# A change to a kernel

A Trainium2 kernel in Tile. Each change is traced through the code before it is run; then its result is given, and at the end why.

## The inputs

From the reference program:

~~~python
D_MODEL = 1024
BATCH = 1
SEQ = 512
DEPTH = 2
GRID_W = 64
CTX_LEN = 256
HEAD_DIM = 64
A_HEADS = 6
A_KV = 2
B_HEADS = 4
B_QK_DIM = HEAD_DIM // 2
C_HEADS = 6
C_KV = 2
MIX_WIDTH = (A_HEADS + B_HEADS + C_HEADS) * HEAD_DIM
IN_WIDTHS = (A_HEADS * HEAD_DIM, A_KV * HEAD_DIM, A_KV * HEAD_DIM,
             B_HEADS * HEAD_DIM, B_HEADS * HEAD_DIM, B_HEADS * HEAD_DIM,
             C_HEADS * HEAD_DIM, C_KV * HEAD_DIM, C_KV * HEAD_DIM)
IN_WIDTH = sum(IN_WIDTHS)
D_FF = -(-(8 * D_MODEL) // (3 * 256)) * 256
WINDOW = 128
Q_BLOCK = 128
ROPE_THETA = 10000.0
EPS = 1e-6
NEG_INF = -1e30
kernel_name = 'hybrid_parallel_heads_dit_block'
_drawn_inputs = setup_inputs
def setup_inputs(seed: int = 0) -> dict:
    key = jax.random.key(seed)
    ks = jax.random.split(key, 24)
    D = D_MODEL
    def nrm(k, shape, scale):
        return jax.random.normal(k, shape, jnp.float32) * scale
    return {
        'x': nrm(ks[0], (BATCH, SEQ, D), 1.0),
        'c': nrm(ks[1], (BATCH, D), 1.0),
        'ctx': nrm(ks[2], (BATCH, CTX_LEN, D), 1.0),
        'c_ctx': nrm(ks[3], (D,), 1.0),
        'w_ada': nrm(ks[4], (DEPTH, D, 6 * D), 0.5 * D ** -0.5),
        'b_ada': nrm(ks[5], (DEPTH, 6 * D), 0.02),
        'g_attn': 1.0 + nrm(ks[6], (DEPTH, D), 0.05),
        'g_ffn': 1.0 + nrm(ks[7], (DEPTH, D), 0.05),
        'w_in': nrm(ks[8], (DEPTH, D, IN_WIDTH), D ** -0.5),
        'g_q': 1.0 + nrm(ks[9], (DEPTH, HEAD_DIM), 0.05),
        'g_k': 1.0 + nrm(ks[10], (DEPTH, HEAD_DIM), 0.05),
        'lam_q1': nrm(ks[11], (DEPTH, B_QK_DIM), 0.1),
        'lam_k1': nrm(ks[12], (DEPTH, B_QK_DIM), 0.1),
        'lam_q2': nrm(ks[13], (DEPTH, B_QK_DIM), 0.1),
        'lam_k2': nrm(ks[14], (DEPTH, B_QK_DIM), 0.1),
        'g_subln': 1.0 + nrm(ks[15], (DEPTH, HEAD_DIM), 0.05),
        'sink_logit': nrm(ks[16], (DEPTH, C_HEADS), 0.5),
        'w_out': nrm(ks[17], (DEPTH, MIX_WIDTH, D), MIX_WIDTH ** -0.5),
        'w_ff1': nrm(ks[18], (DEPTH, D, D_FF), D ** -0.5),
        'w_ff3': nrm(ks[19], (DEPTH, D, D_FF), D ** -0.5),
        'w_ff2': nrm(ks[20], (DEPTH, D_FF, D), D_FF ** -0.5),
        'g_final': 1.0 + nrm(ks[21], (D,), 0.05),
    }
def setup_inputs(seed=0):
    import zlib
    import numpy as np
    out = dict(_drawn_inputs(seed))
    spreads = {}
    factors = {'g_attn': 7.139,
     'g_q': 8.0,
     'g_k': 8.0,
     'lam_q1': 5.791,
     'lam_k1': 8.0,
     'lam_q2': 8.0,
     'lam_k2': 8.0,
     'g_subln': 6.975,
     'sink_logit': 8.0}
    for name, (base, spread) in spreads.items():
        noise = np.random.default_rng([zlib.crc32(name.encode()), seed]).standard_normal(out[name].shape)
        drawn = base * np.exp(spread * noise) if base else spread * noise
        out[name] = jnp.asarray(drawn.astype(out[name].dtype))
    for name, factor in factors.items():
        out[name] = (out[name] * factor).astype(out[name].dtype)
    return out
~~~

## The kernel

This version passes the check below. Parts that the changes do not touch are left out, as marked.

~~~python
# ... lines 1 to 3 stand in the diff
import concourse.bass as bass
import concourse.tile as tile
from concourse import mybir
from concourse._compat import with_exitstack
F32 = mybir.dt.float32
F32R = mybir.dt.float32r
AF = mybir.ActivationFunctionType
ALU = mybir.AluOpType
AX = mybir.AxisListType
PSUM = bass.MemoryType.PSUM
DRAM = bass.MemoryType.DRAM
D = 1024
KT = 8
SEQ = 512
CTX = 256
NX = 4
NC = 2
DFF = 2816
FT = DFF // 128
EPS = 1e-6
MASKED = -1e30
# ... lines 25 to 30 stand in the diff
    tc: tile.TileContext,
    x, c, ctx_in, c_ctx, w_ada, b_ada, g_attn, g_ffn, w_in, g_q, g_k,
    lam_q1, lam_k1, lam_q2, lam_k2, g_subln, sink_logit, w_out, w_ff1, w_ff3, w_ff2, g_final,
    k_ident, k_mask, k_ones, k_ropeA, k_ropeB,
# ... lines 35 to 45 stand in the diff
    cnt = [0]
    def nm(s):
# ... lines 48 to 62 stand in the diff
        return cp.tile([128] + list(shape), dt, tag=name, name=name)
    prow = C([128], "prow")
    sp.dma_start(prow[0:8], c.rearrange("b (k p) -> (b k) p", p=128))
    sp.dma_start(prow[8:16], c_ctx.rearrange("(k p) -> k p", p=128))
    ident = C([128], "ident")
    sp.dma_start(ident, k_ident)
    sp.dma_start(prow[16:32], g_attn.rearrange("l (k p) -> (l k) p", p=128))
    sp.dma_start(prow[32:48], g_ffn.rearrange("l (k p) -> (l k) p", p=128))
    for h in range(2):
        sp.dma_start(prow[48:50, 64 * h:64 * h + 64], g_subln)
    brow = C([512], "brow")
    sp.dma_start(brow[0:24], b_ada.rearrange("l (j n) -> (l j) n", n=512))
    pcol = C([50], "pcol")
# ... lines 76 to 78 left out
    cstat = C([KT, 32], "cstat")
# ... lines 80 to 82 left out
    mhalf = C([8], "mhalf")
    pool.memset(mhalf, -0.5)
    gscr = dr.tile([2, 2, 2, 1024], F32, tag="gscr", name="gscr")
    def ada_block(l, blk):
        ps = [PT() for _ in range(4)]
        for kt in range(KT):
            ws = []
            for a in range(2):
                w = U([1024], name="wa")
                c0 = blk * 2048 + a * 1024
                sp.dma_start(w, w_ada[l, kt * 128:kt * 128 + 128, c0:c0 + 1024])
                ws.append(w)
            for g in range(4):
                pe.matmul(ps[g][32 * g:32 * g + 32, :], lhsT=cstat[:, kt, :],
                          rhs=ws[g // 2][:, (g % 2) * 512:(g % 2) * 512 + 512], start=(kt == 0), stop=False)
        for g in range(4):
            j = l * 12 + blk * 4 + g
            pe.matmul(ps[g][32 * g:32 * g + 32, :], lhsT=ident[0:24, j:j + 1].to_broadcast([24, 32]),
# ... lines 101 to 113 stand in the diff
        sc = C([2, 4, 2], "sc" + tag)
        sh = C([2, 4, 2], "sh" + tag)
        for a in range(2):
            dve.scalar_tensor_tensor(
                sc[:, a], qc[:, :, a, :], 1.0,
                gcol[:, 4 * a:4 * a + 4].rearrange("p (j o) -> p j o", o=1).to_broadcast([128, 4, 2]),
                op0=ALU.add, op1=ALU.mult)
            dve.tensor_copy(sh[:, a], qs[:, :, a, :])
        return sc.rearrange("p a j r -> p (a j) r"), sh.rearrange("p a j r -> p (a j) r")
    def gate_write(l, w, R, g0):
        for a in range(2):
            g = g0 + a
# ... lines 126 to 132 stand in the diff
        q = ada_cols(ada_block(l, 0))
        mods[l, 0] = norm_coefs(q[:, :, 0:2, :], q[:, :, 2:4, :], pcol[:, 16 + 8 * l:24 + 8 * l], f"a{l}")
    def ada_rest(l):
        R1 = ada_block(l, 1)
        q1 = ada_cols(R1)
        gate_write(l, 0, R1, 0)
        R2 = ada_block(l, 2)
# ... lines 140 to 142 left out
    def split_w(load, shape):
        st = U(shape, name="ws")
        load(st)
        hi = U(shape, F32R, name="wh")
        act.copy(hi, st)
        lo = U(shape, F32R, name="wl")
        dve.tensor_tensor(lo, st, f(hi), ALU.subtract)
        return hi, lo
    def row_rstd(xt, junk):
        ss = tiny(1)
        act.activation(junk, xt, AF.Square, accum_out=ss)
        ms = tiny(1)
        dve.tensor_scalar(ms, ss, 1.0 / D, EPS, op0=ALU.mult, op1=ALU.add)
        rs = tiny(1)
        pool.tensor_tensor(rs, ms, mhalf[:, 0:1], ALU.pow)
        return rs
    def new_hT():
        hx = [[U([2, 512], F32R, name="hx") for _ in range(2)] for _ in range(4)]
        hc = [[U([4, 256], F32R, name="hc") for _ in range(2)] for _ in range(2)]
        return hx, hc
    def norm_tile(xt, i, r, coef, hT):
# ... lines 164 to 166 left out
        rs = row_rstd(xt, xn)
        dve.tensor_scalar_mul(xn, xt, rs)
        t2 = U([8, 128], name="t2")
        for hf in range(2):
# ... lines 171 to 174 left out
            for j in range(4):
                kt = 4 * hf + j
                dve.tensor_scalar(t2[:, kt, :], t[:, 128 * j:128 * j + 128], sc[:, kt, r:r + 1], sh[:, kt, r:r + 1],
                                  op0=ALU.mult, op1=ALU.add)
# ... lines 179 to 181 left out
            parts = [(hc[a], t2[:, 4 * a:4 * a + 4, :]) for a in range(2)]
        for (hi, lo), src in parts:
            act.copy(hi[:, :, 128 * i:128 * i + 128], src)
            dve.tensor_tensor(lo[:, :, 128 * i:128 * i + 128], src, f(hi[:, :, 128 * i:128 * i + 128]), ALU.subtract)
    def h_stat(hT, r, i, kt, hl):
        hx, hc = hT
        if r == 0:
# ... lines 189 to 195 stand in the diff
        src = x[0] if r == 0 else ctx_in[0]
        sp.dma_start(t, src[128 * i:128 * i + 128, :])
        xt0[r, i] = t
    identR = C([128], "identR", F32R)
    act.copy(identR, ident)
    mst = U([384], name="mst")
    sp.dma_start(mst, k_mask)
    maskR = C([384], "maskR", F32R)
    act.copy(maskR, mst)
    ones = C([128], "ones")
    sp.dma_start(ones, k_ones)
    ropeA = C([NX, 2, 64], "ropeA")
    sp.dma_start(ropeA, k_ropeA)
    ropeB = C([NX, 2, 32], "ropeB")
    sp.dma_start(ropeB, k_ropeB)
    sinkb = C([2, 6], "sinkb")
    sp.dma_start(sinkb.rearrange("p l h -> p (l h)"), sink_logit.rearrange("(o l) h -> o (l h)", o=1).to_broadcast([128, 12]))
    nsink = C([2, 6], "nsink")
    dve.tensor_scalar_mul(nsink, sinkb, -1.0)
    gqk = C([2, 2, 64], "gqk")
    for a, src in enumerate((g_q, g_k)):
        sp.dma_start(gqk[:, :, a, :], src.rearrange("(o l) d -> o l d", o=1).to_broadcast([128, 2, 64]))
    dve.tensor_scalar_mul(gqk[:, :, 0, :], gqk[:, :, 0, :], SA)
    lamt = C([2, 2, 2, 32], "lamt")
    for a, (s1, s2) in enumerate(((lam_q1, lam_q2), (lam_k1, lam_k2))):
        for b, src in enumerate((s1, s2)):
            sp.dma_start(lamt[:, :, a, b, :], src.rearrange("(o l) d -> o l d", o=1).to_broadcast([128, 2, 32]))
    lamp = C([2, 2, 32], "lamp")
    dve.tensor_tensor(lamp, lamt[:, :, 0], lamt[:, :, 1], ALU.mult)
    lame = C([2, 2, 1], "lame")
    dve.tensor_reduce(lame, lamp, axis=AX.X, op=ALU.add)
    act.activation(lame, lame, AF.Exp)
    nlam = C([2], "nlam")
    gsub = C([2], "gsub")
    lam_init = [0.8 - 0.6 * math.exp(-0.3 * l) for l in range(2)]
    for l in range(2):
        dve.scalar_tensor_tensor(nlam[:, l:l + 1], lame[:, l, 1], -lam_init[l], lame[:, l, 0],
                                 op0=ALU.add, op1=ALU.subtract)
        dve.tensor_scalar_mul(gsub[:, l:l + 1], pcol[:, 48 + l:49 + l], 1.0 - lam_init[l])
    epsb = C([1], "epsb")
    dve.memset(epsb, EPS)
    xscr = dr.tile([NX, 128, 1024], F32, tag="xscr", name="xscr")
# ... lines 238 to 248 stand in the diff
                              ALU.mult)
        for a in range(2):
            for hf in range(2):
                gsl = gqk[:, l, a, :].rearrange("p (b h e) -> p b h e", b=2, h=2)
                for b in range(2):
                    dve.tensor_tensor(
                        ropeG[:, a, :, 1, :].rearrange("p t (b h e) -> p t b h e", b=2, h=2)[:, :, b, hf, :],
                        ropeA[:, :, 1, :].rearrange("p t (b h e) -> p t b h e", b=2, h=2)[:, :, b, hf, :],
                        gsl[:, b, 1 - hf:2 - hf, :].to_broadcast([128, NX, 16]),
                        ALU.mult)
        def proj_chunk(segs, use_tiles, evac):
            pieces = []
            for k2 in range(4):
                def load(st, k2=k2):
                    o = 0
                    for c0, n in segs:
                        sp.dma_start(st[:, :, o:o + n],
                                     w_in[l, 256 * k2:256 * k2 + 256, c0:c0 + n].rearrange("(k p) n -> p k n", p=128))
                        o += n
                pieces.append(split_w(load, [2, 512]))
            for r, i in use_tiles:
                t = PT()
                for kt in range(KT):
                    wh, wl = (p[:, kt % 2, :] for p in pieces[kt // 2])
                    for n, (hl, w) in enumerate(((0, wh), (0, wl), (1, wh))):
                        pe.matmul(t, lhsT=h_stat(hT, r, i, kt, hl), rhs=w,
                                  start=(kt == 0 and n == 0), stop=(kt == KT - 1 and n == 2))
                evac(r, i, t)
        Vx = [U([2, 4, 128], F32R, name="vx") for _ in range(4)]
        Vc = [U([4, 2, 128], F32R, name="vc") for _ in range(2)]
        def v_slot(h, kb):
            if kb < 4:
                return Vx[h // 2][:, h % 2, kb, :]
            return Vc[h // 4][:, h % 4, kb - 4, :]
        def evac_v(r, i, t):
            src = t.rearrange("p (h d) -> p h d", d=64)
            if r == 0:
                views = [(Vx[a][:, :, i, :], src[:, 2 * a:2 * a + 2, :]) for a in range(4)]
            else:
                views = [(Vc[a][:, :, i, :], src[:, 4 * a:4 * a + 4, :]) for a in range(2)]
# ... lines 289 to 294 stand in the diff
            key = (grp, r, i // 2)
            if key not in raws:
                raws[key] = U([2, 512], name="raw" + grp)
            return raws[key][:, i % 2, :]
        def rot(dst, src, tab, nh, hw, add_to=None):
            w = 4 * hw
            tb = tab.rearrange("p c (o w) -> p c o w", o=1)
            t1 = S2([nh * w], name="t1")
            dve.tensor_tensor(t1.rearrange("p (n w) -> p n w", w=w), src.rearrange("p (n w) -> p n w", w=w),
                              tb[:, 0].to_broadcast([128, nh, w]), ALU.mult)
            t2 = S2([nh * w], name="t2")
            s4 = src.rearrange("p (n b h e) -> p n b h e", b=2, h=2, e=hw)
            d4 = t2.rearrange("p (n b h e) -> p n b h e", b=2, h=2, e=hw)
            sn = tab[:, 1].rearrange("p (o b h e) -> p o b h e", o=1, b=2, h=2, e=hw)
            for hf in range(2):
                dve.tensor_tensor(d4[:, :, :, hf, :], s4[:, :, :, 1 - hf, :],
                                  sn[:, :, :, hf, :].to_broadcast([128, nh, 2, hw]), ALU.mult)
            pool.tensor_tensor(dst, t1, t2, ALU.add)
        def evac_a(r, i, t):
            dst = raw_tile("a", r, i)
# ... lines 315 to 317 left out
            dve.tensor_reduce(ss, sq.rearrange("p (h d) -> p h d", d=64), axis=AX.X, op=ALU.add)
            ms = tiny(8)
            dve.tensor_scalar(ms, ss, 1.0 / 64, EPS, op0=ALU.mult, op1=ALU.add)
            rs = tiny(8)
            pool.tensor_tensor(rs, ms, mhalf, ALU.pow)
            xn = S2([512], name="qn")
            dve.tensor_tensor(xn.rearrange("p (h d) -> p h d", d=64), t.rearrange("p (h d) -> p h d", d=64),
                              rs.rearrange("p (h o) -> p h o", o=1).to_broadcast([128, 8, 64]), ALU.mult)
            for a, (c0, nh) in enumerate(((0, 6), (384, 2))):
                if r == 0:
                    rot(dst[:, c0:c0 + 64 * nh], xn[:, c0:c0 + 64 * nh], ropeG[:, a, i], nh, 16)
                else:
                    dve.tensor_tensor(dst[:, c0:c0 + 64 * nh].rearrange("p (h d) -> p h d", d=64),
                                      xn[:, c0:c0 + 64 * nh].rearrange("p (h d) -> p h d", d=64),
                                      gqk[:, l, a:a + 1, :].to_broadcast([128, nh, 64]), ALU.mult)
        def evac_plain(grp, nq, scale, tab, nh, hw):
            def ev(r, i, t):
                dst = raw_tile(grp, r, i)
# ... lines 336 to 341 left out
        def stack_ac(grp):
# ... lines 343 to 346 left out
            for r, i in tiles:
                raw = raw_tile(grp, r, i).rearrange("p (h d) -> p h d", d=64)
                jobs = []
                if r == 0 or not last:
# ... lines 351 to 353 left out
                    for h in range(6):
                        dst = Qx[h // 2][:, h % 2] if r == 0 else Qc[h // 4][:, h % 4]
                        jobs.append((f(stq[:, h]).rearrange("p s d -> p (s d)"), dst))
                rk = raw[:, 6:8].rearrange("p h (o d) -> p h o d", o=1).to_broadcast([128, 2, 2, 64])
                stk = S2([2, 2, 2, 64], F32R, name="stk")
                act.copy(stk[:, :, 0], rk)
                dve.tensor_tensor(stk[:, :, 1], rk, f(stk[:, :, 0]), ALU.subtract)
                for g in range(2):
                    for hl in range(2):
                        dst = Kx[g][:, hl] if r == 0 else Kc[:, g, hl]
                        jobs.append((f(stk[:, g, hl]).rearrange("p o d -> p (o d)"), dst))
                run_transposes(jobs, i)
            return Qx, Qc, Kx, Kc
        def stack_b():
            Qx = [U([2, 512], F32R, name="bqx") for _ in range(4)]
            Kx = [U([2, 512], F32R, name="bkx") for _ in range(4)]
            Qc = [U([4, 256], F32R, name="bqc") for _ in range(2)] if not last else None
            Kc = [U([4, 256], F32R, name="bkc") for _ in range(2)]
            for r, i in tiles:
                raw = raw_tile("b", r, i).rearrange("p (m o d) -> p m o d", o=1, d=32)
                jobs = []
                if r == 0 or not last:
                    rq = raw[:, 0:8].to_broadcast([128, 8, 2, 32])
                    stq = U([8, 2, 2, 32], F32R, name="stbq")
                    act.copy(stq[:, :, :, 0, :], rq)
                    dve.tensor_tensor(stq[:, :, :, 1, :], rq, f(stq[:, :, :, 0, :]), ALU.subtract)
                    for m in range(8):
                        dst = Qx[m // 2][:, m % 2] if r == 0 else Qc[m // 4][:, m % 4]
                        jobs.append((f(stq[:, m]).rearrange("p o s d -> p (o s d)"), dst))
                rk = raw[:, 8:16].to_broadcast([128, 8, 2, 32])
                stk = U([8, 2, 2, 32], F32R, name="stbk")
                act.copy(stk[:, :, 0], rk)
                dve.tensor_tensor(stk[:, :, 1], rk, f(stk[:, :, 0]), ALU.subtract)
                for m in range(8):
                    dst = Kx[m // 2][:, m % 2] if r == 0 else Kc[m // 4][:, m % 4]
                    jobs.append((f(stk[:, m]).rearrange("p s o d -> p (s o d)"), dst))
                run_transposes(jobs, i)
            return Qx, Qc, Kx, Kc
        def run_transposes(jobs, i):
            for j0 in range(0, len(jobs), 4):
                t = PT()
                part = jobs[j0:j0 + 4]
# ... lines 396 to 402 stand in the diff
            if r == 0:
                if Ox[kt] is None:
                    Ox[kt] = U([2, 512], F32R, name="ox")
                dst = Ox[kt]
            else:
                if Oc[kt // 2] is None:
                    Oc[kt // 2] = U([2, 2, 256], F32R, name="oc")
                dst = Oc[kt // 2][:, kt % 2]
            act.copy(dst[:, 0, :], src)
            dve.tensor_tensor(dst[:, 1, :], src, f(dst[:, 0, :]), ALU.subtract)
        def softmax_rows(sview, P, sink=None):
            ng = tiny(1)
            dve.tensor_reduce(ng, sview, axis=AX.X, op=ALU.max, negate=True)
            if sink is not None:
# ... lines 417 to 420 left out
            act.activation(P, sview, AF.Exp, bias=ng, accum_out=rsum)
            if sink is not None:
                e = tiny(1)
                act.activation(e, ng, AF.Exp, bias=sinkb[:, l, sink:sink + 1])
                r2 = tiny(1)
                dve.tensor_tensor(r2, rsum, e, ALU.add)
                rsum = r2
            rr = tiny(1)
            dve.reciprocal(rr, rsum)
            return rr
        def pv(Ps, vslots, ncols):
            acc = PT()
            nk = len(vslots)
            for kb, vs in enumerate(vslots):
# ... lines 435 to 438 left out
                act.copy(pt[:, 0, :ncols], t[:, :ncols])
                dve.tensor_tensor(pt[:, 1, :ncols], t[:, :ncols], f(pt[:, 0, :ncols]), ALU.subtract)
                for hl in range(2):
# ... lines 442 to 444 left out
        def join(acc, o32, odd, av, ov):
            lo, hi = slice(0, 64), slice(64, 128)
# ... lines 447 to 451 left out
        def attn_a(stk):
            Qx, Qc, Kx, Kc = stk
            for hp in range(3):
                for r in range(1 if last else 2):
                    n = 512 if r == 0 else 256
                    o32 = S2([512], name="o32")
                    for h in (2 * hp, 2 * hp + 1):
# ... lines 459 to 473 left out
                        acc = pv(Ps, [v_slot(g, kb) for kb in range(0 if r == 0 else 4, 6)], n)
                        join(acc, o32, h % 2, lambda z: z[:, :n], lambda z: z[:, :n])
                    split_o(o32[:, :n], hp, r)
        def attn_b(stk):
            Qx, Qc, Kx, Kc = stk
            for hp in range(2):
                for r in range(1 if last else 2):
                    n = 512 if r == 0 else 256
                    o32 = S2([512], name="o32b")
                    for h in (2 * hp, 2 * hp + 1):
                        Ps = []
                        for i in range(n // 128):
                            k0 = 0 if r == 0 else 512
                            PP, RR = [], []
                            for mm in range(2):
                                m = 2 * h + mm
# ... lines 490 to 495 left out
                                RR.append(softmax_rows(s[:, k0:768], P[:, k0:768]))
                                PP.append(P)
                            nl = tiny(1)
                            dve.tensor_tensor(nl, RR[1], nlam[:, l:l + 1], ALU.mult)
                            dve.tensor_scalar_mul(PP[1][:, k0:768], PP[1][:, k0:768], nl)
                            dve.scalar_tensor_tensor(PP[0][:, k0:768], PP[0][:, k0:768], RR[0], PP[1][:, k0:768],
                                                     op0=ALU.mult, op1=ALU.add)
                            Ps.append((PP[0], k0))
                        acc = pv(Ps, [v_slot(2 + h, kb) for kb in range(0 if r == 0 else 4, 6)], n)
                        join(acc, o32, h % 2, lambda z: z[:, :n], lambda z: z[:, :n])
# ... lines 506 to 510 left out
                    act.activation(rt[:, :n], t[:, :n], AF.Sqrt, scale=1.0 / 64, bias=epsb)
                    rc = S2([512], name="rcb")
                    dve.reciprocal(rc[:, :n], rt[:, :n])
# ... lines 514 to 517 left out
        def attn_c(stk):
            Qx, Qc, Kx, Kc = stk
            o32 = [S2([512], name="o32c") for _ in range(3)]
            for g in range(2):
                for i in range(NX):
                    b0, b1 = max(0, i - 1), min(NX, i + 2)
                    nl = (b1 - b0) * 128
                    m0 = 0 if i > 0 else 128
                    Ps = []
                    for h in range(3 * g, 3 * g + 3):
                        s = PS()
                        q = Qx[h // 2][:, h % 2, 128 * i:128 * i + 128]
                        pe.matmul(s[:, 512:512 + nl], lhsT=identR, rhs=maskR[:, m0:m0 + nl], start=True, stop=False)
                        for hl in range(2):
                            pe.matmul(s[:, 512:512 + nl], lhsT=q, rhs=Kx[g][:, hl, 128 * b0:128 * b1],
                                      start=False, stop=(hl == 1))
                        for hl in range(2):
                            pe.matmul(s[:, 256:512], lhsT=q, rhs=Kc[:, g, hl], start=(hl == 0), stop=(hl == 1))
                        P = U([640], name="Pc")
                        rr = softmax_rows(s[:, 256:512 + nl], P[:, 0:256 + nl], sink=h)
                        dve.tensor_scalar_mul(P[:, 0:256 + nl], P[:, 0:256 + nl], rr)
                        Ps.append((P, 0))
                    vs = [v_slot(6 + g, 4), v_slot(6 + g, 5)] + [v_slot(6 + g, b) for b in range(b0, b1)]
                    acc = pv(Ps, vs, 384)
                    for j in range(3):
                        h = 3 * g + j
                        join(acc, o32[h // 2], h % 2, lambda z: z[:, 128 * j:128 * j + 128] if z is acc else z[:, 0:128],
# ... lines 545 to 547 left out
            if last:
                return
            for hp in range(3):
                o32c = S2([512], name="o32cc")
                for h in (2 * hp, 2 * hp + 1):
                    g = h // 3
                    Ps = []
                    for i in range(NC):
                        s = PS()
                        q = Qc[h // 4][:, h % 4, 128 * i:128 * i + 128]
                        for hl in range(2):
                            pe.matmul(s[:, 0:256], lhsT=q, rhs=Kc[:, g, hl], start=(hl == 0), stop=(hl == 1))
                        P = U([256], name="Pcc")
                        rr = softmax_rows(s[:, 0:256], P, sink=h)
                        dve.tensor_scalar_mul(P, P, rr)
                        Ps.append((P, 0))
# ... lines 564 to 576 stand in the diff
        for r, i in qtiles:
            t = U([1024], name="xr")
            if r == 1:
                src = ctx_in[0, 128 * i:128 * i + 128, :]
            else:
                src = x[0, 128 * i:128 * i + 128, :] if l == 0 else xscr[i]
            sp.dma_start(t, src)
            xt[r, i] = t
        def add_gated(xv, ps, gv):
            tmp = S2([512], name="ag")
            dve.tensor_tensor(tmp, ps, gv, ALU.mult)
            dve.tensor_tensor(xv, xv, tmp, ALU.add)
        wo = []
        for kt in range(KT):
            def load(st, kt=kt):
                sp.dma_start(st, w_out[l, 128 * kt:128 * kt + 128, :])
            wo.append(split_w(load, [1024]))
        hT = None
        for r, i in qtiles:
            ps = [PT(), PT()]
            for kt in range(KT):
                for n, (ol, wl) in enumerate(((0, 0), (0, 1), (1, 0))):
                    st = (Ox[kt][:, ol, 128 * i:128 * i + 128] if r == 0
                          else Oc[kt // 2][:, kt % 2, ol, 128 * i:128 * i + 128])
                    for hf in range(2):
                        pe.matmul(ps[hf], lhsT=st, rhs=wo[kt][wl][:, 512 * hf:512 * hf + 512],
# ... lines 603 to 613 stand in the diff
        def ff_up(ft):
            ws = []
            for src in (w_ff1, w_ff3):
                def load(st, src=src):
                    sp.dma_start(st, src[l, :, 128 * ft:128 * ft + 128].rearrange("(k p) n -> p k n", p=128))
                ws.append(split_w(load, [8, 128]))
            hs = []
            for wh, wl in ws:
                s = PS()
                for kt in range(KT):
                    for n, (w, hl) in enumerate(((wh, 0), (wh, 1), (wl, 0))):
                        pe.matmul(s[:, 0:512], lhsT=w[:, kt, :], rhs=hx[kt // 2][hl][:, kt % 2, :],
                                  start=(kt == 0 and n == 0), stop=(kt == KT - 1 and n == 2))
                        if not last:
                            pe.matmul(s[:, 512:768], lhsT=w[:, kt, :], rhs=hc[kt // 4][hl][:, kt % 4, :],
                                      start=(kt == 0 and n == 0), stop=(kt == KT - 1 and n == 2))
                hs.append(s)
# ... lines 631 to 634 left out
            act.copy(gh[:, :ncol], sg[:, :ncol])
            gl = U([768], F32R, name="gl")
            dve.tensor_tensor(gl[:, :ncol], sg[:, :ncol], f(gh[:, :ncol]), ALU.subtract)
            def load2(st):
                sp.dma_start(st, w_ff2[l, 128 * ft:128 * ft + 128, :])
            return gh, gl, split_w(load2, [1024])
        def ff_down(blk, part):
            for r, i in part:
                c0 = 128 * i if r == 0 else 512 + 128 * i
                ps = [PT(), PT()]
                for b, (gh, gl, (wh, wl)) in enumerate(blk):
                    for n, (gg, w) in enumerate(((gh, wh), (gh, wl), (gl, wh))):
                        for hf in range(2):
                            pe.matmul(ps[hf], lhsT=gg[:, c0:c0 + 128], rhs=w[:, 512 * hf:512 * hf + 512],
                                      start=(b == 0 and n == 0), stop=(b == len(blk) - 1 and n == 2))
                for hf in range(2):
                    add_gated(xt[r, i][:, 512 * hf:512 * hf + 512], ps[hf],
                              (gfx if r == 0 else gfc)[:, 512 * hf:512 * hf + 512])
        prev = None
        nq = len(qtiles)
        for b in range(FT // 2):
            cur = []
            for j in range(2):
                cur.append(ff_up(2 * b + j))
                if prev is not None:
# ... lines 660 to 667 stand in the diff
            xt0 = xt
        else:
            gf = U([1024], name="gf")
            sp.dma_start(gf, g_final.rearrange("(o d) -> o d", o=1).to_broadcast([128, 1024]))
            for i in range(NX):
                y = U([1024], name="y")
# ... lines 674 to 679 stand in the diff
    t = np.arange(SEQ)
    ang = [(p.astype(np.float32)[:, None] * fr[None, :]).astype(np.float32) for p in (t // grid_w, t % grid_w)]
    cos = [np.cos(a.astype(np.float64)) for a in ang]
    sin = [np.sin(a.astype(np.float64)) for a in ang]
    tab = np.stack([np.concatenate([cos[0], cos[0], cos[1], cos[1]], 1),
                    np.concatenate([-sin[0], sin[0], -sin[1], sin[1]], 1)], 1)
    return np.ascontiguousarray(tab.reshape(NX, 128, 2, width).transpose(1, 0, 2, 3).astype(np.float32))
def _constants():
    i, j = np.arange(128)[:, None], np.arange(128)[None, :]
    left = np.where(j >= i, 0.0, MASKED)
    right = np.where(j <= i, 0.0, MASKED)
    return {
        "ident": np.eye(128, dtype=np.float32),
        "mask": np.concatenate([left, np.zeros((128, 128)), right], 1).astype(np.float32),
        "ones": np.kron(np.eye(2), np.ones((64, 64))).astype(np.float32),
# ... lines 695 to 697 left out
_INS = ['x', 'c', 'ctx', 'c_ctx', 'w_ada', 'b_ada', 'g_attn', 'g_ffn', 'w_in', 'g_q', 'g_k', 'lam_q1', 'lam_k1',
        'lam_q2', 'lam_k2', 'g_subln', 'sink_logit', 'w_out', 'w_ff1', 'w_ff3', 'w_ff2', 'g_final']
_OUTS = [((1, 512, 1024), 'float32')]
def kernel(**inputs):
    import numpy as _np
    import concourse.bacc as _bacc
    import concourse.tile as _tile
    from concourse import mybir as _mybir
    from concourse.bass_utils import run_bass_kernel_spmd as _run
    nc = _bacc.Bacc("TRN2", target_bir_lowering=False, num_devices=1)
    arrays, args = {}, []
    given = [(f"in_{n}_dram", _np.ascontiguousarray(inputs[n])) for n in _INS]
    given += [(f"const_{n}_dram", a) for n, a in _constants().items()]
    for name, a in given:
        arrays[name] = a
        args.append(nc.dram_tensor(name, a.shape, _mybir.dt.from_np(a.dtype), kind="ExternalInput").ap())
    for i, (shape, dtype) in enumerate(_OUTS):
        dt = _mybir.dt.from_np(_np.dtype(dtype))
        args.append(nc.dram_tensor(f"out_{i}_dram", shape, dt, kind="ExternalOutput").ap())
    with _tile.TileContext(nc) as tc:
        dit_block(tc, *args)
    r = _run(nc, [arrays], core_ids=[0])
    got = tuple(r.results[0][f"out_{i}_dram"] for i in range(len(_OUTS)))
    return got[0]
~~~

## The check

Each version is built for the chip and then run in the instruction-level simulator with its race detector on. The run must end, and the outputs must be finite and agree with the reference within bounds. A version can fail by a data race, a semaphore race, a deadlock, NaN or inf, wrong values, a read of memory that it has not written, or a refusal by the build. The simulator fills memory that was never written with NaN and refuses most reads of bytes that still belong to an earlier tile. Tile gives a tile its slot at its first write; tiles of one tag take their slots in the order in which the code first writes them, while other ready work may be reordered; a deadlock over slots is found when the kernel is built.

## Change 1, to the kernel above

~~~diff
--- before.py
+++ after.py
@@ -1,3 +1,4 @@
+import heapq
 import math
 from contextlib import ExitStack
 import numpy as np
@@ -25,6 +26,285 @@
 A0, B0, C0 = 0, 640, 1408
 SA = 0.125
 SB = 32.0 ** -0.5
+NU, NS, NY = 42, 6, 24
+class _Op:
+    __slots__ = ("eng", "call", "deps", "cost", "lat", "first", "tiles", "pos", "dma", "users", "left", "ready", "end", "name", "prio", "alts", "tag")
+class _Queue:
+    def __init__(self, plan, eng):
+        self.plan, self.eng = plan, eng
+    def __getattr__(self, method):
+        def record(*args, **kw):
+            self.plan.record(self.eng, method, args, kw)
+        return record
+class Plan:
+    AFTER = {"pe": 0.20, "act": 0.17, "dve": 0.12, "pool": 0.17, "sp": 2.0}
+    def __init__(self, nc):
+        self.nc = nc
+        self.real = {"pe": nc.tensor, "act": nc.scalar, "dve": nc.vector, "pool": nc.gpsimd, "sp": nc.sync}
+        self.ops, self.acc, self.tile_tag, self.bufs = [], {}, {}, {}
+        self.first, self.last, self.alloc = {}, {}, {}
+        self.ext = set()
+        self.shift = 0
+        self.label = ""
+    def queue(self, eng):
+        return _Queue(self, eng)
+    def tile(self, pool, bufs, shape, dt, tag, name):
+        t = pool.tile(shape, dt, tag=tag, name=name)
+        self.tile_tag[t.tensor.name] = tag
+        self.bufs[tag] = bufs
+        return t
+    @staticmethod
+    def region(ap):
+        shape = ap.tensor.shape
+        dims = [(s, n) for s, n in ap.ap]
+        if ap.space == DRAM:
+            lo = ap.offset
+            hi = lo + sum(s * (n - 1) for s, n in dims) + 1
+            size = int(np.prod(shape))
+            g = max(1, -(-size // 256))
+            a, b = lo // g, (hi - 1) // g
+            return ((1 << (b - a + 1)) - 1) << a
+        row = int(np.prod(shape[1:]))
+        g = max(1, row // 64)
+        p0, f0 = divmod(ap.offset, row)
+        p1 = p0 + dims[0][1]
+        starts = [f0]
+        inner = 1
+        free = sorted(dims[1:], reverse=True)
+        while free and free[-1][0] <= inner:
+            s, n = free.pop()
+            inner = max(inner, s * (n - 1) + inner)
+        for s, n in free:
+            starts = [a + s * k for a in starts for k in range(n)]
+        cols = 0
+        for a in starts:
+            i, j = a // g, (a + inner - 1) // g
+            cols |= ((1 << (j - i + 1)) - 1) << i
+        m = 0
+        for q in range(p0 // 32, (p1 - 1) // 32 + 1):
+            m |= cols << (130 * q)
+        return m
+    @staticmethod
+    def is_ap(a):
+        return hasattr(a, "ap") and hasattr(a, "tensor")
+    def cost(self, eng, method, args, kw):
+        out = args[0]
+        n = int(np.prod(out.shape[1:]))
+        src = args[1] if len(args) > 1 and self.is_ap(args[1]) else None
+        if method == "dma_start":
+            return int(np.prod(out.shape)) * 4 / 345e3
+        if eng == "pe":
+            if method == "transpose":
+                return 0.109
+            rhs = kw["rhs"]
+            n = rhs.shape[-1]
+            if rhs.dtype == F32R:
+                return max(n, 256) / 2400 + 0.003 if n >= 256 else 0.213
+            cyc = n * 4 / 2400 if n > 64 else 0.426
+            return cyc + 0.003 if out.shape[0] > 32 else n / 2400 + 0.016
+        if method == "tensor_reduce":
+            n = int(np.prod(args[1].shape[1:]))
+        aps = [a for a in list(args) + list(kw.values()) if self.is_ap(a)]
+        psum = any(a.space == PSUM for a in aps)
+        if eng == "dve":
+            rate = 0.96
+            if not psum and method in ("tensor_copy", "tensor_scalar", "tensor_scalar_mul"):
+                rate = 1.92
+            if method == "reciprocal":
+                rate = 0.96
+            extra = sum(0.03 for a in args[2:] if self.is_ap(a) and method.startswith("tensor_scalar"))
+            return n / rate / 1000 + 0.066 + extra
+        if eng == "act":
+            extra = sum(0.06 for k in ("bias", "scale") if self.is_ap(kw.get(k)))
+            if self.is_ap(kw.get("accum_out")):
+                extra += 0.09
+            return n / 1200 + 0.055 + extra
+        if eng == "pool":
+            if method == "memset":
+                return n / 1200 + 0.06
+            if len(args) > 3 and args[3] == ALU.pow:
+                return n * 198 / 1200 + 0.1
+            return n * (2.5 if method == "tensor_tensor" else 4.0) / 1200 + 0.1
+        raise AssertionError(method)
+    def record(self, eng, method, args, kw):
+        op = _Op()
+        alts = eng.split("|")
+        op.alts = [(e, m, self.cost(e, m, args, kw)) for e, m in
+                   ((e, {"copy": {"act": "copy", "dve": "tensor_copy", "pool": "tensor_copy"}[e]}.get(method, method)
+                     if method == "copy" else method) for e in alts)]
+        op.eng = alts[0]
+        op.call = (args, kw)
+        op.pos = len(self.ops)
+        op.prio = op.pos + self.shift
+        op.tag = self.label
+        op.dma = method == "dma_start"
+        writes = [args[0]] + ([kw["accum_out"]] if self.is_ap(kw.get("accum_out")) else [])
+        reads = [a for a in list(args[1:]) + [v for k, v in kw.items() if k != "accum_out"] if self.is_ap(a)]
+        deps, tiles = set(), set()
+        todo = []
+        for aps, wr in ((reads, False), (writes, True)):
+            for ap in aps:
+                name = ap.tensor.name
+                if name in self.ext:
+                    continue
+                m = self.region(ap)
+                ws, rs = self.acc.setdefault(name, ([], []))
+                for o, mm in ws:
+                    if mm & m:
+                        deps.add(o)
+                if wr:
+                    for o, mm in rs:
+                        if mm & m:
+                            deps.add(o)
+                todo.append((name, m, wr))
+                if name in self.tile_tag:
+                    tiles.add(name)
+        for name, m, wr in todo:
+            ws, rs = self.acc[name]
+            if wr:
+                ws[:] = [(o, mm) for o, mm in ws if mm & ~m] + [(op.pos, m)]
+                rs[:] = [(o, mm) for o, mm in rs if mm & ~m]
+            else:
+                rs.append((op.pos, m))
+        deps.discard(op.pos)
+        op.deps = deps
+        op.first = [t for t in tiles if t not in self.first]
+        for t in tiles:
+            self.first.setdefault(t, op.pos)
+            self.last[t] = op.pos
+        op.tiles = tiles
+        self.ops.append(op)
+    def schedule(self):
+        ops = self.ops
+        n = len(ops)
+        for op in ops:
+            op.users, op.left, op.ready, op.end = [], len(op.deps), 0.0, None
+        for op in ops:
+            for d in op.deps:
+                ops[d].users.append(op)
+        n_acc = {}
+        for op in ops:
+            for t in op.tiles:
+                n_acc[t] = n_acc.get(t, 0) + 1
+        level = {tag: np.zeros(n + 1, np.int32) for tag in self.bufs}
+        for t, a in self.first.items():
+            level[self.tile_tag[t]][a:self.last[t] + 1] += 1
+        for tag, lv in level.items():
+            if lv.max() > self.bufs[tag]:
+                raise ValueError(f"{tag}: {lv.max()} tiles alive of {self.bufs[tag]} at {ops[int(lv.argmax())].tag}")
+        slots = {tag: [0.0] * b for tag, b in self.bufs.items()}
+        t_end = {t: 0.0 for t in n_acc}
+        free_at = {e: 0.0 for e in self.real}
+        dma_free = 0.0
+        table = None
+        cand = {e: [] for e in self.real}
+        frontier = 0
+        done = [False] * n
+        order = []
+        def add(op):
+            for e, m, c in op.alts:
+                heapq.heappush(cand[e], (op.prio, op.pos, m, c))
+        for op in ops:
+            if op.left == 0:
+                add(op)
+        while len(order) < n:
+            best = None
+            for e in sorted(free_at, key=free_at.get):
+                t0 = free_at[e]
+                if best is not None and t0 > best[0]:
+                    break
+                keep, pick, soon = [], None, None
+                heap = cand[e]
+                seen, full = 0, set()
+                while heap and seen < 60:
+                    item = heapq.heappop(heap)
+                    op = ops[item[1]]
+                    if done[item[1]]:
+                        continue
+                    keep.append(item)
+                    seen += 1
+                    at = max(t0, op.ready)
+                    ok = True
+                    for e2, _, c2 in op.alts:
+                        if e2 != e and max(free_at[e2], op.ready) + c2 < at + item[3]:
+                            ok = False
+                    if not ok:
+                        continue
+                    need = {}
+                    for t in op.first:
+                        tag = self.tile_tag[t]
+                        need.setdefault(tag, []).append(t)
+                    for tag, ts in need.items():
+                        if tag in full:
+                            ok = False
+                            break
+                        if len(slots[tag]) < len(ts):
+                            ok = False
+                            break
+                        at = max(at, sorted(slots[tag])[len(ts) - 1])
+                        lv = level[tag]
+                        a = frontier
+                        b = min(self.first[t] for t in ts)
+                        if b > a and lv[a:b].max() + len(ts) > self.bufs[tag]:
+                            ok = False
+                            full.add(tag)
+                            break
+                    if not ok:
+                        continue
+                    if at <= t0 + 1e-9:
+                        pick = (at, item)
+                        break
+                    if soon is None or at < soon[0] - 1e-9:
+                        soon = (at, item)
+                for it in keep:
+                    heapq.heappush(heap, it)
+                got = pick or soon
+                if got is not None and (best is None or got[0] < best[0]):
+                    best = (got[0], e, got[1])
+            if best is None:
+                raise ValueError("no instruction can go next")
+            at, e, (_, pos, method, c) = best
+            op = ops[pos]
+            done[pos] = True
+            for t in op.first:
+                tag = self.tile_tag[t]
+                i = min(range(len(slots[tag])), key=lambda k: slots[tag][k])
+                slots[tag].pop(i)
+                self.alloc[t] = min(frontier, self.first[t])
+                level[tag][self.alloc[t]:self.first[t]] += 1
+            if op.dma:
+                free_at[e] = at + 0.06
+                begin = max(at + 1.4, dma_free)
+                dma_free = begin + c
+                op.end = dma_free + self.AFTER["sp"]
+                free_at[e] = max(free_at[e], at + 0.5)
+            else:
+                free_at[e] = at + c
+                op.end = at + c + self.AFTER[e]
+            op.name = (e, method, at, c)
+            order.append(op)
+            for t in op.tiles:
+                t_end[t] = max(t_end[t], op.end)
+                n_acc[t] -= 1
+                if n_acc[t] == 0:
+                    tag = self.tile_tag[t]
+                    slots[tag].append(t_end[t])
+                    level[tag][self.alloc[t]:self.last[t] + 1] -= 1
+            while frontier < n and done[frontier]:
+                frontier += 1
+            for u in op.users:
+                u.left -= 1
+                u.ready = max(u.ready, op.end if op.name[0] != "pe" or u.eng != "pe" else at + c)
+                if u.left == 0:
+                    add(u)
+        return order
+    def issue(self, order):
+        out = []
+        for op in order:
+            e, method = op.name[:2]
+            args, kw = op.call
+            out.append(getattr(self.real[e], method)(*args, **kw))
+        return out
 @with_exitstack
 def dit_block(
     ctx: ExitStack,
@@ -35,11 +315,16 @@
     out,
 ):
     nc = tc.nc
-    act, dve, pe, pool, sp = nc.scalar, nc.vector, nc.tensor, nc.gpsimd, nc.sync
+    plan = Plan(nc)
+    plan.ext = {a.tensor.name for a in (
+        x, c, ctx_in, c_ctx, w_ada, b_ada, g_attn, g_ffn, w_in, g_q, g_k, lam_q1, lam_k1, lam_q2, lam_k2,
+        g_subln, sink_logit, w_out, w_ff1, w_ff3, w_ff2, g_final, k_ident, k_mask, k_ones, k_ropeA, k_ropeB, out)}
+    act, dve, pe, pool, sp = (plan.queue(e) for e in ("act", "dve", "pe", "pool", "sp"))
+    ad, dp, dap = plan.queue("act|dve"), plan.queue("dve|pool"), plan.queue("dve|act|pool")
     cp = ctx.enter_context(tc.tile_pool(name="cp", bufs=1))
-    up = ctx.enter_context(tc.tile_pool(name="up", bufs=42))
-    sm = ctx.enter_context(tc.tile_pool(name="sm", bufs=6))
-    ty = ctx.enter_context(tc.tile_pool(name="ty", bufs=16))
+    up = ctx.enter_context(tc.tile_pool(name="up", bufs=NU))
+    sm = ctx.enter_context(tc.tile_pool(name="sm", bufs=NS))
+    ty = ctx.enter_context(tc.tile_pool(name="ty", bufs=NY))
     pS = ctx.enter_context(tc.tile_pool(name="pS", bufs=2, space=PSUM))
     pT = ctx.enter_context(tc.tile_pool(name="pT", bufs=4, space=PSUM))
     dr = ctx.enter_context(tc.tile_pool(name="dr", bufs=1, space=DRAM))
@@ -48,15 +333,15 @@
         cnt[0] += 1
         return f"{s}{cnt[0]}"
     def U(shape, dt=F32, name="u"):
-        return up.tile([128] + list(shape), dt, tag="u", name=nm(name))
+        return plan.tile(up, NU, [128] + list(shape), dt, "u", nm(name))
     def S2(shape, dt=F32, name="s"):
-        return sm.tile([128] + list(shape), dt, tag="s", name=nm(name))
+        return plan.tile(sm, NS, [128] + list(shape), dt, "s", nm(name))
     def tiny(n, name="t"):
-        return ty.tile([128, n], F32, tag="y", name=nm(name))
+        return plan.tile(ty, NY, [128, n], F32, "y", nm(name))
     def PT():
-        return pT.tile([128, 512], F32, tag="T", name=nm("pT"))
+        return plan.tile(pT, 4, [128, 512], F32, "T", nm("pT"))
     def PS():
-        return pS.tile([128, 1024], F32, tag="S", name=nm("pS"))
+        return plan.tile(pS, 2, [128, 1024], F32, "S", nm("pS"))
     def f(ap):
         return ap.bitcast(F32)
     def C(shape, name, dt=F32):
@@ -101,13 +386,13 @@
                       rhs=brow[0:24, :], start=False, stop=True)
         R = S2([512], name="R")
         for g in range(4):
-            (act.copy if g % 2 else dve.tensor_copy)(R[32 * g:32 * g + 32, :], ps[g][32 * g:32 * g + 32, :])
+            ad.copy(R[32 * g:32 * g + 32, :], ps[g][32 * g:32 * g + 32, :])
         return R
     def ada_cols(R):
         t = PT()
         for j in range(4):
             pe.transpose(t[:, 128 * j:128 * j + 128], R[:, 128 * j:128 * j + 128], ident)
-        q = ty.tile([128, 4, 4, 2], F32, tag="cols", name=nm("cols"), bufs=4)
+        q = C([4, 4, 2], nm("cols"))
         dve.tensor_copy(q, t.rearrange("p (j g r) -> p j g r", j=4, r=32)[:, :, :, 0:2])
         return q
     def norm_coefs(qs, qc, gcol, tag):
@@ -126,7 +411,7 @@
             sp.dma_start(gscr[l, w, :, 512 * a:512 * a + 512], R[32 * g:32 * g + 2, :])
     def gate_read(l, w, r):
         gt = U([1024], name="gate")
-        sp.dma_start(gt, gscr[l, w, r:r + 1, :].partition_broadcast(128) if False else gscr[l, w, r:r + 1, :].to_broadcast([128, 1024]))
+        sp.dma_start(gt, gscr[l, w, r:r + 1, :].to_broadcast([128, 1024]))
         return gt
     mods = {}
     def ada_attn(l):
@@ -189,7 +474,9 @@
             return hx[kt // 2][hl][:, kt % 2, 128 * i:128 * i + 128]
         return hc[kt // 4][hl][:, kt % 4, 128 * i:128 * i + 128]
     tiles = [(0, i) for i in range(NX)] + [(1, i) for i in range(NC)]
+    plan.label = "ada0"
     ada_attn(0)
+    plan.label = f"x0"
     xt0 = {}
     for r, i in tiles:
         t = U([1024], name="x")
@@ -238,11 +525,13 @@
     for l in range(2):
         last = l == 1
         qtiles = tiles if not last else tiles[:NX]
+        plan.label = f"normA{l}"
         hT = new_hT()
         for r, i in tiles:
             norm_tile(xt0[r, i], i, r, mods[l, 0], hT)
         xt0 = {}
-        ropeG = cp.tile([128, 2, NX, 2, 64], F32, tag="ropeG", name=f"ropeG{l}")
+        plan.label = f"rope{l}"
+        ropeG = plan.tile(cp, 1, [128, 2, NX, 2, 64], F32, "ropeG", f"ropeG{l}")
         for a in range(2):
             dve.tensor_tensor(ropeG[:, a], ropeA,
                               gqk[:, l, a:a + 1, :].rearrange("p (o q) d -> p o q d", o=1).to_broadcast([128, NX, 2, 64]),
@@ -289,6 +578,7 @@
             for dst, s in views:
                 act.copy(dst[:, :, 0:64], s)
                 dve.tensor_tensor(dst[:, :, 64:128], s, f(dst[:, :, 0:64]), ALU.subtract)
+        plan.label = f"projV{l}"
         proj_chunk([(512, 128), (1152, 256), (1920, 128)], tiles, evac_v)
         raws = {}
         def raw_tile(grp, r, i):
@@ -396,7 +686,7 @@
                 for j, (src, _) in enumerate(part):
                     pe.transpose(t[:, 128 * j:128 * j + 128], src, ident)
                 for j, (_, dst) in enumerate(part):
-                    (act.copy if j % 2 else dve.tensor_copy)(dst[:, 128 * i:128 * i + 128], t[:, 128 * j:128 * j + 128])
+                    ad.copy(dst[:, 128 * i:128 * i + 128], t[:, 128 * j:128 * j + 128])
         Ox = [None] * 8
         Oc = [None] * 4
         def split_o(src, kt, r, c0=0, n=None):
@@ -564,13 +854,21 @@
                     acc = pv(Ps, [v_slot(6 + g, 4), v_slot(6 + g, 5)], 256)
                     join(acc, o32c, h % 2, lambda z: z[:, :256], lambda z: z[:, :256])
                 split_o(o32c[:, :256], 5 + hp, 1)
+        plan.label = f"projA{l}"
         proj_chunk([(A0, 512)], tiles, evac_a)
+        plan.label = f"projB{l}"
         proj_chunk([(B0, 512)], tiles, evac_plain("b", 256, SB, ropeB, 16, 8))
+        plan.label = f"projC{l}"
         proj_chunk([(C0, 512)], tiles, evac_plain("c", 384, SA, ropeA, 8, 16))
+        plan.label = f"attA{l}"
         attn_a(stack_ac("a"))
+        plan.label = f"adaR{l}"
         ada_rest(l)
+        plan.label = f"attB{l}"
         attn_b(stack_b())
+        plan.label = f"attC{l}"
         attn_c(stack_ac("c"))
+        plan.label = f"out{l}"
         gx = gate_read(l, 0, 0)
         gc = gate_read(l, 0, 1) if not last else None
         xt = {}
@@ -603,11 +901,13 @@
                                   start=(kt == 0 and n == 0), stop=(kt == KT - 1 and n == 2))
             for hf in range(2):
                 add_gated(xt[r, i][:, 512 * hf:512 * hf + 512], ps[hf], (gx if r == 0 else gc)[:, 512 * hf:512 * hf + 512])
+        plan.label = f"normF{l}"
         hx = [[U([2, 512], F32R, name="hx") for _ in range(2)] for _ in range(4)]
         hc = [[U([4, 256], F32R, name="hc") for _ in range(2)] for _ in range(2)] if not last else None
         hT = (hx, hc)
         for r, i in qtiles:
             norm_tile(xt[r, i], i, r, mods[l, 1], hT)
+        plan.label = f"ffn{l}"
         gfx = gate_read(l, 1, 0)
         gfc = gate_read(l, 1, 1) if not last else None
         ncol = 768 if not last else 512
@@ -660,8 +960,11 @@
                     ff_down(prev, qtiles[:nq // 2] if j == 0 else qtiles[nq // 2:])
             prev = cur
         if not last:
+            plan.label = f"ada1"
             ada_attn(1)
+        plan.label = f"ffE{l}"
         ff_down(prev, qtiles)
+        plan.label = f"end{l}"
         if not last:
             for i in range(NX):
                 sp.dma_start(xscr[i], xt[0, i])
@@ -674,6 +977,9 @@
                 rs = row_rstd(xt[0, i], y)
                 dve.scalar_tensor_tensor(y, xt[0, i], rs, gf, op0=ALU.mult, op1=ALU.mult)
                 sp.dma_start(out[0, 128 * i:128 * i + 128, :], y)
+    order = plan.schedule()
+    with tc.manual_schedule():
+        plan.issue(order)
 def _rope_table(width, grid_w=64):
     half = width // 4
     fr = np.float32(10000.0) ** (-np.arange(half, dtype=np.float32) / np.float32(half))
~~~

### Trace

1. The diff in order.
   - Import of `heapq`; `NU, NS, NY = 42, 6, 24`.
   - `_Op`, `_Queue`, `Plan`: every engine call is recorded, ordered by a host-side list scheduler, then issued.
   - `act, dve, pe, pool, sp` become recording queues; `ad`, `dp`, `dap` are multi-engine queues.
   - Pool `ty` goes from 16 to 24 buffers; `U`, `S2`, `tiny`, `PT`, `PS` go through `plan.tile` (tags u, s, y, T, S).
   - `ada_block` and `run_transposes` evacuate PSUM with `ad.copy`.
   - `ada_cols`: `q` becomes a constant tile with its own tag.
   - `gate_read`: a dead conditional is dropped.
   - Labels; `ropeG` goes through `plan.tile(cp, 1, ...)`.
   - At the end: `plan.schedule()`, then `plan.issue(order)` under `tc.manual_schedule()`.

2. Space. `ty` grows by 8 small tiles, 32 B each if padded to 32 B: 256 B. The `cols` tag held 4 x 128 B; now six calls (three per layer, two layers) make 6 x 128 B, which adds 256 B. Tag u is 42 x 4096 = 172032 B and tag s is 6 x 2048 = 12288 B. The printed constants come to about 18 KiB (`ropeG` 4096, `brow` 2048, `ropeA` 2048, `maskR` 1536 and so on). The sum is near 203000 B of about 208 KiB, so about 9 KiB stays free. PSUM keeps 2 x 2 + 4 = 8 banks.

3. Operands of `ad.copy`. Does an engine without PSUM access ever receive one? Alternatives come from `"act|dve"` only, mapped to `copy` and `tensor_copy`, in fp32 or F32R into SBUF. The Trainium skill's PSUM page allows ScalarE and VectorE to read PSUM. `dp` and `dap` are not used in any printed line. That closes.

4. Dependency masks. For `ps[g][32 * g:32 * g + 32, :]` with g = 3, row = 512, granule 8, p0 = 96, quadrant 3: `cols << 390`, disjoint from quadrant 2. A row never needs more than 127 granules (row 127, granule 1), under the 130 shift. A step of 0 leaves `inner` unchanged, so broadcasts stay covered. DRAM `gscr` has 8192 elements, granule 32, and a `gate_read` after its writes meets their bits. Read-after-write, write-after-read and write-after-write therefore hold within one tensor name.

5. Accumulation groups. Could reordering let one group's `start` clear another's bits? In `ff_up`, `s[:, 0:512]` and `s[:, 512:768]` are separate 2 KiB banks; in `attn_c`, `s[:, 256:512]` and `s[:, 512:512+nl]` likewise. Within a group every matmul writes the same region, so write-after-write edges keep the recorded order. The printed groups are safe.

6. Slots in the plan. Which op asks for a slot? `op.first = [t for t in tiles if t not in self.first]`: only the op recorded first for a tile. `schedule` tests slots and levels only `for t in op.first`. Another op on the same tile, with a disjoint region, carries no slot test. Is it held behind the first op by something else? Only by `op.deps`, which arise from overlapping masks of one tensor name. Two writers of disjoint parts have no edge. So the second writer can precede the op that holds the plan's allocation. Whether this occurs needs a concrete pair.

7. The concrete pair: `ropeG`, tag with one buffer, tiles `ropeG0` and `ropeG1`.
   - Layer l, a = 0: `dve.tensor_tensor(ropeG[:, a], ropeA, gqk[:, l, a:a + 1, :]...)`. Recorded first, so it has `op.first = [ropeG1]` when l = 1.
   - Layer l, a = 1: the same statement writes `ropeG[:, 1]`. Row is 2 x 4 x 2 x 64 = 1024 elements, granule 16; a = 0 covers granules 0 to 31, a = 1 covers 32 to 63. The masks are disjoint, so there is no edge and `op.first` is empty.
   - Inputs of the l = 1, a = 1 op: `ropeA` and `gqk[:, 1, 1, :]`, each filled once by a DMA during setup. `ropeG0` has a different name, so nothing in layer 0 is a dependency.

8. When does the scheduler pick it? `op.left` reaches 0 as soon as the two constant loads are scheduled, and `add` puts it on the `dve` heap. Its priority is late, but `pick` takes the first candidate with `at <= t0`, scanning up to 60. Candidates enter the heap only when every producer is already ordered, so the heap is short while layer 0 waits for its 2.1 MB w_in chunks and for transposes and matmuls. Whenever no layer 0 op is startable at once, this op is. The reads of `ropeG0` are `rot(..., ropeG[:, a, i], nh, 16)` in `evac_a`, recorded after the whole of projV. They need the projA weights loaded and split, 24 matmuls for the first tile, then the square, reduce, `pow` (about 1.4 us on Pool by the plan's own cost) and normalise. DVE has idle instants long before the last `rot` read.
   The a = 0 op of `ropeG1` does wait: `slots["ropeG"]` is empty while `ropeG0` has accesses left, giving `len(slots[tag]) < len(ts)`. Its a = 1 sibling does not. The half-row ops that follow with a = 1 are let through in the same way.

9. What happens at issue? `plan.issue` emits the write to `ropeG1[:, 1]` on VectorE ahead of layer 0's `rot` reads of `ropeG0`, also VectorE. Tile gives `ropeG1` its slot at this first write. The single slot belongs to `ropeG0`, which is released only after all its accessors. Those include `tensor_tensor(... tb[:, 0] ...)` and `sn` reads later in the same VectorE order. The Trainium skill's PSUM page states that VectorE's queue is strict FIFO. The write waits for the reads and the reads stand behind the write: a cycle. Could the order be mended afterwards? The order is handed over under `tc.manual_schedule()`, and no printed line reorders it.

10. Does the plan itself stop earlier? `schedule` raises only when no candidate exists or when a tag's recorded lifetimes exceed its buffers. Recorded lifetimes of `ropeG0` and `ropeG1` are disjoint, so the maximum is 1. The a = 0 op gets its slot once `ropeG0`'s last read is ordered. The plan finishes with the bad order and no complaint.

11. Other uses of the same gap: `Vx[a][:, :, i, :]` for i = 1 against i = 0, and `Qx[0][:, 1]` against `Qx[0][:, 0]` under `ad.copy`. They need a full level at the right moment, so they are possible rather than certain.

12. Weighing. Operands, space, masks and accumulation groups close. The `ropeG1` write ahead of `ropeG0`'s reads follows from constant-only inputs and an idle DVE, with one slot to share. The forecast is a slot deadlock found during the build.

Verdict before the run: it deadlocks (chance of passing: 9 in 100).

### Result

The version deadlocked.

~~~text
DeadlockException: Deadlock detected!
Tile pT77_175 (needed by I-4294, InstMatmult from kernel.py::306) is waiting for a slot of tag 'T' of pool 'pT' (bufs=4); all of that tag's slots are held by pT104_203, pT105_204, pT106_205, pT71_169.
If the tiles on a line above must be live at the same time, raise bufs= for their tag or give some of them another tag.
  line 1023, in kernel: with _tile.TileContext(nc) as tc:
~~~

## Trying a fix

Step 6 found this gap: slots are tested only for `op.first`. By count, pT77 likely belongs to `norm_tile` (1, 0), where a later disjoint transpose skips the test; pT104 to pT106 are projV accumulators and pT71 an earlier norm tile. Every unallocated tile an operation touches needs the test.

~~~diff
--- before.py
+++ after.py
@@ -231,4 +231,5 @@
                     if not ok:
                         continue
+                    op.first = [t for t in sorted(op.tiles) if t not in self.alloc]
                     need = {}
                     for t in op.first:
~~~

Whichever operation touches a tile first now passes the slot and level tests and books the slot, for T, `ropeG` and every other planned tag. The frontier operation is scanned first and its tile is already counted in `level`, so the plan cannot strand it. No space is added. What remains is a second fault in the new order, such as a missed dependency in left-out lines; that seems less likely than a pass. Chance of passing: 80 in 100.

The patched version passed the check.

The run confirms that testing each tile at the first operation ordered on it, whichever that is, removes the deadlock; the patched version was not run on a chip. The patch cures the fault for the check and gives up only the premature starts that had no booked slot; the plan's reordering stays. The run did not test who owned pT77, pT71 and pT104 to pT106: those owners were counted partly through left-out lines, and the transposes of `norm_tile` stand in left-out lines too.

## Why change 1 failed

The rule comes from the description of the check and the code, and the message agrees: Tile gives a slot at a tile's first issued write, so a plan that fixes the issue order has to book the slot at that same operation. Column blocks of a `T` tile have disjoint masks, so no edge holds a sibling transpose behind the recorded first. Before the change no plan reordered the calls, and Tile kept the first writes of a tag in the order of the code.

On a chip. The build stops while the instructions are being ordered, so no program exists and nothing reaches a chip.

The trace in hindsight. Step 6 decided it: "Another op on the same tile, with a disjoint region, carries no slot test."

The instance in steps 7 to 9 and 12 is not the reported one: the message names tag `T` of pool `pT`, not `ropeG`. The message does not refute that instance; whether it would also have deadlocked was not run. Step 8's "the heap is short" is a guess. Step 11 lists `Vx` and `Qx` but omits the transposes into `T`.

Step 2's six `cols` calls rest partly on left-out lines. Recounted and right: 8 banks, 24 matmuls, 32 granules, about 1.4 us. The patched version lacks the `ropeG1` gap too, since every unallocated tile is tested.

To carry over. When a host-side scheduler reorders recorded instructions, check that its slot booking follows the first op it issues on a tile, not the first recorded, wherever several ops write disjoint parts of that tile.
